# A change to a kernel

A Trainium2 kernel in raw Bass. Each change is traced through the code before it is run; then its result is given, and at the end why.

## The inputs

From the reference program:

~~~python
D_MODEL = 1024
BATCH = 1
SEQ = 512
DEPTH = 2
DEC_BATCH = 8
DEC_SEQ = 1
PAST_LEN = 2048
PAGE_SIZE = 128
N_BRANCH = 4
BRANCH_WIDTH = D_MODEL // 2
SC_CONV_W = 3
CF_CONV_W = 31
N_HEADS = 8
N_KV_HEADS = 2
HEAD_DIM = 64
GROUP = N_HEADS // N_KV_HEADS
WINDOW = 128
ATTN_BLOCK = 128
ROPE_THETA = 10000.0
GLA_HEADS = 4
GLA_DK = 64
GLA_DV = BRANCH_WIDTH // GLA_HEADS
GLA_GATE_RANK = 16
GLA_GATE_NORM = 16.0
GLA_CHUNK = 64
D_FF = -(-8 * D_MODEL // (3 * 256)) * 256
NEG_INF = -1e30
RMS_EPS = 1e-6
LN_EPS = 1e-5
IN_SPLITS = (BRANCH_WIDTH, BRANCH_WIDTH, BRANCH_WIDTH,
             BRANCH_WIDTH, BRANCH_WIDTH,
             N_HEADS * HEAD_DIM, N_KV_HEADS * HEAD_DIM, N_KV_HEADS * HEAD_DIM,
             GLA_HEADS * GLA_DK, GLA_HEADS * GLA_DK, GLA_HEADS * GLA_DV,
             GLA_HEADS * GLA_DV, GLA_GATE_RANK,
             N_BRANCH * D_MODEL)
IN_WIDTH = sum(IN_SPLITS)
IN_SPLIT_POINTS = tuple(int(s) for s in np.cumsum(IN_SPLITS)[:-1])
~~~

The reference program's inputs, by name, type and shape:

~~~text
x_prompt: float32 [1, 512, 1024]
x_sample: float32 [8, 1, 1024]
cache_swa_k: float32 [2, 8, 128, 2, 64]
cache_swa_v: float32 [2, 8, 128, 2, 64]
state_sconv: float32 [2, 8, 2, 512]
state_cconv: float32 [2, 8, 30, 512]
state_gla: float32 [2, 8, 4, 64, 128]
norm_mix: float32 [2, 1024]
w_in: float32 [2, 1024, 8976]
conv_short: float32 [2, 3, 512]
conv_conf: float32 [2, 31, 512]
conv_conf_b: float32 [2, 512]
conf_ln_g: float32 [2, 512]
conf_ln_b: float32 [2, 512]
q_norm: float32 [2, 64]
k_norm: float32 [2, 64]
attn_sinks: float32 [2, 8]
w_gla_gate: float32 [2, 16, 256]
b_gla_gate: float32 [2, 256]
gla_norm: float32 [2, 128]
w_branch: float32 [2, 4, 512, 1024]
w_out: float32 [2, 1024, 1024]
norm_ffn: float32 [2, 1024]
w_ffn_in: float32 [2, 1024, 5632]
w_ffn_out: float32 [2, 2816, 1024]
~~~

## The kernel

This version passes the check below. Parts that the changes do not touch are left out, as marked.

~~~python
from contextlib import ExitStack
import numpy as np
import concourse.bass as bass
from concourse import mybir
F32 = mybir.dt.float32
F32R = mybir.dt.float32r
BF16 = mybir.dt.bfloat16
U32 = mybir.dt.uint32
ALU = mybir.AluOpType
ACT = mybir.ActivationFunctionType
AX = mybir.AxisListType.X
P = 128
D_MODEL = 1024
SEQ = 512
DEPTH = 2
NS = 8
T = SEQ + NS
TH = T // 2
BW = 512
KD = D_MODEL // P
KB = BW // P
HEAD = 64
GROUP = 4
NKV = 2
WIN = 128
NQ = NS * NKV * GROUP
CHUNK = 64
NCHUNK = SEQ // CHUNK
NBLK = SEQ // P
D_FF = 2816
FC = D_FF // P
FA = 12
FB = FC - FA
W1, W2 = 3, 31
RMS_EPS, LN_EPS = 1e-6, 1e-5
NEG = -1e30
C_SCH, C_SCB, C_SCC, C_CFA, C_CFB = 0, 512, 1024, 1536, 2048
C_AQ, C_AK, C_AV, C_GQ, C_GK, C_GV, C_GG, C_GA, C_GATE = 2560, 3072, 3200, 3328, 3584, 3840, 4352, 4864, 4880
SLOTS = []
def _add(kind, *chunks):
    for c in chunks:
        SLOTS.append((kind, c))
# ... lines 43 to 52 left out
def _gate_steps(r):
    for half in range(2):
        _add(("gate", r), *range(4 * half, 4 * half + 4))
        _add(("branch", r), *range(4 * half, 4 * half + 4))
# ... lines 57 to 65 left out
NSLOT = len(SLOTS)
FIRST = {}
for _n, _k in enumerate(SLOTS):
    FIRST.setdefault(_k[0], _n)
S_AQ, S_AV, S_SCH, S_GATE_A, S_GQ, S_GA, S_GATE_C, S_GATE_B, S_GATE_D = (
    FIRST[k] for k in ("aq", "av", "sch", ("gate", 0), "gq", "ga", ("gate", 2), ("gate", 1), ("gate", 3)))
TILE_OF = []
# ... lines 73 to 83 left out
TILES_MIX = _t
TILE_LEN = [1024] * TILES_MIX
for _t in TILE_OF[S_GA][0]:
    TILE_LEN[_t] = 512
LAST_USE = {t: n for n, (ts, _) in enumerate(TILE_OF) for t in ts}
TILE_LEN += [1024] * 2
UNITS_MIX = TILES_MIX // 2
UNITS_O = KD // 2
UNITS = UNITS_MIX + UNITS_O + FA + KD + FB + KD
N_O = NSLOT
# ... lines 94 to 97 left out
T_O = TILES_MIX
T_F1A = T_O + KD
T_F2A = T_F1A + 2 * FA
T_F1B = T_F2A + 2 * KD
T_F2B = T_F1B + 2 * FB
ATT = [S_AV + n for n in (7, 9, 11, 13, 19, 21, 24, 28)]
SATT = S_AV + 4
G_VT, G_Z, G_KDT, G_U = S_GA + 1, S_GA + 3, S_GA + 9, S_GA + 12
LN0 = S_GA + 14
G_A = [S_GA + 18 + 2 * b for b in range(NBLK)]
G_S = [S_GA + 27, S_GA + 29]
G_N = S_GA + 32
TAPS = [(c, w) for w in range(W2) for c in (0, 1)] + [(2, w) for w in range(W2)]
TAPS_AT = {}
_left = len(TAPS)
for _first, _last, _m in ((4, 7, 3), (8, 9, 4), (10, 17, 2), (20, 23, 1), (29, 29, 2), (30, 33, 1), (34, 37, 2),
                          (38, 41, 1), (42, 53, 3)):
    for _n in range(_first, _last + 1):
# ... lines 116 to 118 left out
PAR = {}
# ... lines 120 to 124 left out
NPAR = _at
CST = {}
# ... lines 127 to 131 left out
NCST = _at
def constants():
# ... lines 134 to 138 left out
    ang = np.tile(ang.T, (4, 1))
    q = np.arange(P)
    def put(name, v):
        a, b = CST[name]
        c[:v.shape[0], a:b] = v
# ... lines 144 to 161 left out
    scanm = np.tile(((tt % CHUNK != 0) & (tt < SEQ)).astype(np.float32), (P, 1))
    return c, glam, scanm
def build(nc, wt, xt, gm, par, cst, glam_d, scan_d, kc, vc, scst, ccst, gst,
          yt, o_sc, o_scs, o_cc, o_ccs, o_k, o_ks, o_v, o_vs, o_g, o_gs):
    ctx = ExitStack()
    with ctx:
        at = [2048]
        def place(name, shape, dt=F32, offset=None):
            size = int(np.prod(shape[1:])) * mybir.dt.size(dt)
            off = at[0] if offset is None else offset
            if offset is None:
                at[0] += (size + 31) // 32 * 32
            return nc.alloc_sbuf_tensor_at(name, list(shape), dt, offset=off)
        SL = T * 4
# ... lines 176 to 188 left out
        ssum = place("ssum", [P, T])
# ... lines 190 to 199 left out
        cfu = place("cfu", [P, KB, W2 - 1 + SEQ])
        gqz = place("gqz", [P, 2, NS, 2 * NS + 2], offset=cfu_at + NS * P * 4)
        cacc = place("cacc", [P, KB, T])
# ... lines 203 to 212 left out
        s0 = [place("s0", [P, NS, P], offset=base + 6 * SL), place("s1", [P, NS, P], offset=cfu_at)]
# ... lines 214 to 234 left out
        def sm(a, b, rows=P):
            return small[0:rows, a:b]
# ... lines 237 to 244 left out
        def cst_(name, rows=P):
            a, b = CST[name]
            return cs[0:rows, a:b]
        def par_(name, i=0, n=1, rows=P):
            a = PAR[name][0] + i
            return pr[0:rows, a:a + n]
        cosm, sinm, ident, ones = cst_("cos"), cst_("sin"), cst_("ident"), cst_("ones")
        acc = ctx.enter_context(nc.psum_tensor("acc", [P, 2, 2, 512], F32))
        m4 = ctx.enter_context(nc.psum_tensor("m4", [P, 4, 512], F32))
        def acc_of(slot):
            return acc[:, slot, :, 0:TH]
        def flat(t):
            return t[:].rearrange("p a n -> p (a n)")
        def halves(ap):
            return ap.rearrange("p (a n) -> p a n", a=2)
        def m_halves(b):
            return m4[:, b:b + 2, 0:TH]
        def column(t, j):
            if isinstance(j, int):
                return t[:, j]
            return t[:, bass.ds(j, 1)].rearrange("p a n -> p (a n)")
        sems = []
        def sem(name):
            s = ctx.enter_context(nc.semaphore(name))
            sems.append(s)
            return s
# ... lines 271 to 274 left out
        names = """hi_done lo_done acc_done acc_out
# ... lines 276 to 278 left out
            qk_sq qk_ss qk_ln qk_rn qk_n qk_rot qk_out
            qz_zero gqz_zero v_t v_copied s_q s_scores s_sub s_exp s_p s_t s_tc s_pv s_out
            a_s a_max a_exp a_p a_t a_tc a_o a_out
            gv_t gv_c g_z g_abs g_log g_scan g_e1 g_e2 g_gap g_e3 g_prep g_kdt g_kdc g_u g_state
            ln_sum ln_xc ln_sq ln_var ln_r ln_y ln_e ln_o
            ga_a ga_m ga_o ga_out gs_v gs_mm gs_s gs_q gs_o gs_t gs_g gqz_done gn_sq gn_mm gn_r gn_o
            h_x h_e h_r h_t h_h h_hi h_lo conv_done conv3_done qk_r cf_written sc_written sc_o mg_done add_done gg_done sh_out ss_sq vec_order act_order pool_order""".split()
        s = {n: sem(n) for n in names}
        last_sem, first_sem = sems[-1], sems[0]
        class Steps:
            def __init__(self, eng, order):
                self.eng, self.order, self.count = eng, order, {}
            def __call__(self, ins, name=None):
                name = name or self.order
                self.count[name] = self.count.get(name, 0) + 1
                ins.then_inc(s[name], 1)
                self.last = name, self.count[name]
                return self.last
            def settled(self):
                self.need(self.last)
            def need(self, *points):
                for name, value in points:
                    self.eng.wait_ge(s[name], value)
        with nc.Block() as block:
            @block.sync
            def _(sp):
                for k in range(2):
                    ks = slice(k * KD // 2, (k + 1) * KD // 2)
                    sp.dma_start(x[:, ks], xt[:, ks]).then_inc(s[("x_in", "x_in2")[k]], 16)
                sp.dma_start(raw[:, 0], wt[0]).then_inc(raw_in[0], 16)
                sp.dma_start(raw[:, 1], wt[1]).then_inc(raw_in[1], 16)
                sp.dma_start(cs[:], cst).then_inc(cst_in, 16)
                sp.dma_start(glam[:], glam_d).then_inc(cst_in, 16)
                sp.dma_start(scanm[:], scan_d).then_inc(cst_in, 16)
                sp.dma_start(yt, xt).then_inc(y_out, 16)
                sp.wait_ge(raw_in[1], 16)
            @block.scalar
            def _(a):
# ... lines 317 to 319 left out
                for k in range(KD):
# ... lines 321 to 324 left out
                    if k >= 2:
                        a.wait_ge(s["ss_done"], k - 1)
                    nc.scalar.activation(tmp[:, k % 2], x[:, k], ACT.Square).then_inc(s["ss_sq"], 1)
                a.wait_ge(raw_in[0], 16)
                for t in range(2):
# ... lines 330 to 332 left out
            def _(dve):
                nc.vector.memset(small[:], 0.0)
                dve.wait_ge(s["gm_in"], 16)
                for k in range(KD):
                    dve.wait_ge(s["xhi_done"], k + 1)
                    nc.vector.scalar_tensor_tensor(out=xlo[:, k], in0=x[:, k], scalar=gmix[:, k:k + 1],
                                                   in1=xhi[:, k].bitcast(F32), op0=ALU.mult, op1=ALU.subtract)
                    dve.wait_ge(s["ss_sq"], k + 1)
                    if k == 0:
                        nc.vector.tensor_copy(ssum[:], tmp[:, 0]).then_inc(s["ss_done"], 1)
                    else:
                        dve.wait_ge(s["ss_done"], k)
                        nc.vector.tensor_tensor(ssum[:], ssum[:], tmp[:, k % 2], ALU.add).then_inc(s["ss_done"], 1)
                for t in range(2):
                    dve.wait_ge(s["hi_done"], t + 1)
# ... lines 348 to 350 left out
        with nc.Fori(0, DEPTH) as layer:
            with nc.Block() as block:
                @block.sync
                def _(sp):
                    def unit(u, e, width):
                        if not (isinstance(u, int) and u == 2):
                            sp.wait_ge(s["lo_done"], u * 2 - 4)
                        sp.dma_start(raw[:, e, 0:width], wt[bass.ds(layer * UNITS + u, 1), :, 0:width]
                                     .rearrange("a p n -> (a p) n")).then_inc(raw_in[e], 16)
                    def units(first, last, width):
                        with sp.Fori(0, (last - first) // 2) as i:
                            for e in range(2):
                                unit(i * 2 + (first + e), e, width)
# ... lines 364 to 373 left out
                def _(pe):
                    def product(out, a_hi, a_lo, b_hi, b_lo, first, last):
                        for n, (a, b) in enumerate(((a_lo, b_hi), (a_hi, b_lo), (a_hi, b_hi))):
                            for h in range(2):
                                ins = nc.tensor.matmul(out[:, h], a, b[:, h * TH:h * TH + TH],
                                                       start=first and n == 0, stop=last and n == 2)
                        return ins
                    def tile_ready(t):
                        if not (isinstance(t, int) and t < 2):
                            pe.wait_ge(s["lo_done"], t - 1)
                    def sum_over_channels(bank, operands, name, k_ready=None):
                        n = len(operands)
                        for k, o in enumerate(operands):
                            for h in range(2):
                                ins = nc.tensor.matmul(m4[:, bank + h, 0:TH], ones, o[:, h * TH:h * TH + TH],
                                                       start=k == 0, stop=k == n - 1)
                        ins.then_inc(s[name], 1)
                    def side(n):
# ... lines 392 to 485 left out
                                for h in range(2):
                                    ins = nc.tensor.matmul(m4[:, 2 * p + h, 0:TH], par_("wg", p * P, P, 16),
                                                           tmp[0:16, 2, h * TH:h * TH + TH], start=True, stop=True)
                            ins.then_inc(s["g_z"], 1)
                        if n == G_KDT:
                            pe.wait_ge(s["g_prep"], 2)
                            for b in range(NBLK):
                                for p in range(2):
                                    o = (b % 2) * 256 + p * P
                                    nc.tensor.transpose(m4[:, b // 2, o:o + P], gb[:, p, b * P:b * P + P], ident)
                            for p in range(2):
                                nc.tensor.transpose(m4[0:NS, 2, p * P:p * P + P], gb[:, p, SEQ:T], ident)
                            for h in range(4):
                                ins = nc.tensor.transpose(m4[0:NS, 3, h * P:h * P + P], gv[:, h, SEQ:T], ident)
                            ins.then_inc(s["g_kdt"], 1)
                        if n == G_U:
                            pe.wait_ge(s["g_kdc"], 1)
                            for c in range(NCHUNK):
                                r = slice((c % 2) * CHUNK, (c % 2) * CHUNK + CHUNK)
                                for h in range(4):
                                    o = ((c // 2) % 2) * 256 + (h // 2) * P
                                    ins = nc.tensor.matmul(
                                        m4[(h % 2) * HEAD:(h % 2) * HEAD + HEAD, (c % 2) * 2 + c // 4, o:o + P],
                                        kdt[r, c // 2, h * HEAD:h * HEAD + HEAD], vtok[r, c // 2, h * P:h * P + P],
                                        start=True, stop=True)
                            ins.then_inc(s["g_u"], 1)
                        if n == LN0:
                            pe.wait_ge(s["g_state"], 1)
                            pe.wait_ge(s["conv_done"], 1)
                            pe.wait_ge(s["conv3_done"], 1)
                            sum_over_channels(0, [cacc[:, c] for c in range(KB)], "ln_sum")
                        if n == LN0 + 2:
                            pe.wait_ge(s["ln_sq"], 1)
                            sum_over_channels(0, [cfu[:, c, 0:T] for c in range(KB)], "ln_var")
                        for b in range(NBLK):
                            if n == G_A[b] + 1:
                                pe.wait_ge(s["ga_m"], b + 1)
                                if b:
                                    pe.wait_ge(s["ga_out"], b)
                                for h in range(4):
# ... lines 526 to 535 left out
                                        ins = nc.tensor.matmul(m4[:, 2 + hh, o:o + CHUNK], sh[r, ch - 1, p],
                                                               gq[r, p, t0:t0 + CHUNK], start=False, stop=cc == 1)
                                ins.then_inc(s["ga_o"], 1)
                        for b in range(NBLK):
                            if n == G_A[b]:
                                if b == 0:
                                    pe.wait_ge(s["ln_r"], 1)
                                else:
                                    pe.wait_ge(s["ga_m"], b)
                                for p in range(2):
                                    for hh in range(2):
                                        r = slice(hh * HEAD, hh * HEAD + HEAD)
                                        ins = nc.tensor.matmul(m4[:, hh, p * P:p * P + P], gk[r, p, b * P:b * P + P],
                                                               gq[r, p, b * P:b * P + P], start=True, stop=True)
                                ins.then_inc(s["ga_a"], 1)
                        for p in range(2):
                            if n == G_S[p]:
                                pe.wait_ge(s["gs_v"], p + 1)
                                pe.wait_ge(s[f"s{p}_in"], 16)
                                if p == 0:
                                    pe.wait_ge(s["ga_out"], NBLK)
                                else:
                                    pe.wait_ge(s["gs_s"], 1)
# ... lines 559 to 615 left out
                    def whole(n, t, e, bh, bl, ready=None, first=0):
                        pe.wait_ge(s["acc_out"], n - 1)
                        tile_ready(t)
                        ts = (e + first) % 4
                        for k in range(KD):
                            if ready is not None:
                                pe.wait_ge(s[ready], k + 1)
                            w = slice(k * P, k * P + P)
                            ins = product(acc_of(e % 2), whi[:, ts, w], wlo[:, ts, w], bh[:, k], bl[:, k],
                                          k == 0, k == KD - 1)
                        ins.then_inc(s["acc_done"], 1)
# ... lines 627 to 643 left out
                    def ffn_in(n0, t0, count, first_half):
                        whole(n0, t0, 0, xhi, xlo, "xlo_done" if first_half else None, t0)
                        if first_half:
                            pe.wait_ge(s["ss_done"], KD)
                            sum_over_channels(0, [ssum], "ss_mm")
                        for e in range(1, 4):
                            whole(n0 + e, t0 + e, e, xhi, xlo, None, t0)
                        with pe.Fori(1, count // 2) as i:
                            for e in range(4):
                                whole(i * 4 + (n0 + e), i * 4 + (t0 + e), e, xhi, xlo, None, t0)
                    def ffn_out(n0, t0, count, before):
                        half = count // 2
                        def chunk(n, t, e, ready):
                            pe.wait_ge(s["acc_out"], n - 1)
                            tile_ready(t + 1)
                            for k in range(count):
                                if ready:
                                    pe.wait_ge(s["h_lo"], before + k + 1)
                                ts = (2 * e + k // half + t0) % 4
                                w = slice((k % half) * P, (k % half) * P + P)
                                ins = product(acc_of(e), whi[:, ts, w], wlo[:, ts, w], hhi[:, k], hlo[:, k],
                                              k == 0, k == count - 1)
                            ins.then_inc(s["acc_done"], 1)
# ... lines 667 to 676 left out
                def _(a):
                    st = Steps(a, "act_order")
                    def act(out, in_, func=ACT.Copy, name=None, **kw):
                        return st(nc.scalar.activation(out, in_, func, **kw), name)
                    def load(out, in_, name):
                        a.dma_start(out, in_).then_inc(s[name], 16)
                    def of(d):
                        n = len(d.shape)
                        v = d[bass.ds(layer, 1)]
                        names = " ".join("abcdef"[:n - 1])
                        return v.rearrange(f"z {names} -> (z a) {' '.join('bcdef'[:n - 2])}")
                    def hi(e, ts, length, count=None, free=None, off=0):
                        if count is not None:
                            a.wait_ge(raw_in[e], count)
                        if free is not None:
                            a.wait_ge(s["acc_done"], free)
                        nc.scalar.activation(whi[:, ts, 0:length], raw[:, e, off:off + length], ACT.Copy)\
                            .then_inc(s["hi_done"], 1)
                    def mix_hi(t):
                        hi((t // 2) % 2, t % 4, TILE_LEN[t], 16 * (t // 4) if t % 2 == 0 and t >= 4 else None,
                           LAST_USE[t - 4] + 1 if t >= 4 else None, (t % 2) * 1024)
                    def rsqrt(out, in_, scale, eps, first, last):
                        st.need(act(out, in_, ACT.Ln, first, scale=scale, bias=eps))
                        act(out.rearrange("p a n -> p (a n)"), out.rearrange("p a n -> p (a n)"), ACT.Exp, last,
                            scale=-0.5)
                    def sigmoid(out, in_, name):
                        st.need(act(out, in_, ACT.Exp, scale=-1.0))
                        st.need(act(out, out, ACT.Ln, bias=1.0))
                        act(out, out, ACT.Exp, name, scale=-1.0)
# ... lines 706 to 714 left out
                    def side(n):
# ... lines 716 to 723 left out
                        if n == S_GATE_A:
                            a.wait_ge(s["sc_written"], KB)
                            load(of(o_sc), scu[:, :, SEQ:SEQ + W1 - 1], "sc_out")
                            load(of(o_scs), scs[:, :, :, 1:W1], "sc_out")
# ... lines 728 to 781 left out
                        for p in range(2):
                            if n == G_Z + 1 + 2 * p:
                                za, ze = gla_tmp(p)
                                a.wait_ge(s["g_abs"], p + 1)
                                st.need(act(ze, ze, ACT.Exp))
                                act(ze, ze, ACT.Ln, "g_log", bias=1.0)
# ... lines 788 to 793 left out
                                act(ze[:, 0:SEQ], ze[:, 0:SEQ], ACT.Exp, "g_e3", scale=1.0 / 16)
                        if n == G_KDT + 1:
                            a.wait_ge(s["g_kdt"], 1)
                            act(kdt[:].rearrange("p (c b) n -> p c (b n)", c=2), m4[:, 0:2])
                            act(kds, m4[0:NS, 2, 0:2 * P])
                            act(vst[:], m4[0:NS, 3], name="g_kdc")
                        if n == LN0:
                            a.wait_ge(s["g_state"], 1)
                            load(o_g_of(), sh[:, NCHUNK - 1], "sh_out")
                        if n == LN0 + 1:
                            a.wait_ge(s["ln_xc"], 1)
                            a.wait_ge(s["cf_out"], 32)
                            for c in range(KB):
                                act(cfu[:, c, 0:T], cacc[:, c], ACT.Square, "ln_sq" if c == KB - 1 else None)
                        if n == LN0 + 3:
                            a.wait_ge(s["ln_var"], 1)
                            rsqrt(halves(tmp[:, 0]), m_halves(0), 1.0 / BW, LN_EPS, None, "ln_r")
                        c = n - (LN0 + 4)
                        if 0 <= c < KB:
                            a.wait_ge(s["ln_y"], c + 1)
                            sigmoid(cfu[:, c, 0:T], cacc[:, c], "ln_e")
                        for b in range(NBLK):
                            if n == G_A[b] + 2:
                                a.wait_ge(s["ga_o"], b + 1)
# ... lines 818 to 821 left out
                        c = n - S_GATE_B
                        if 0 <= c < KB:
                            if c == 0:
                                a.wait_ge(s["acc_done"], S_GATE_B)
                            a.wait_ge(s["ln_o"], c + 1)
                            act(ohi[1][:, c], cacc[:, c], name="o_hi")
                            if c == KB - 1:
                                load(s0[1][:], gst_of(1), "s1_in")
                        for p in range(2):
                            if n == G_S[p] + 2:
                                a.wait_ge(s["gs_q"], p + 1)
                                if p:
                                    a.wait_ge(s["gs_t"], 1)
                                else:
# ... lines 836 to 862 left out
                    def o_g_of():
                        return o_g[bass.ds(layer, 1)].rearrange("z p c n -> (z p) c n")
                    def gst_of(p):
                        return gst[bass.ds(layer, 1), p].rearrange("z p b n -> (z p) b n")
                    def gs_out_of(p):
                        return o_gs[bass.ds(layer, 1), p].rearrange("z p b n -> (z p) b n")
                    def gla_tmp(p):
                        return (tmp[:, 2], ge[:]) if p == 0 else (tmp[:, 0], tmp[:, 1])
                    for n, (kind, c) in enumerate(SLOTS):
# ... lines 872 to 890 left out
                        if kind == "scb":
                            a.wait_ge(s["sc_o"], c + 1)
                            act(ohi[0][:, c], sct[:, c % 2], name="o_hi")
                        if kind == ("branch", 3):
                            a.wait_ge(s["mg_done"], c + 1)
                            act(mhi[:, c], mg[:, c], name="m_hi")
                    assert hi_next[0] == T_O + 2, hi_next
                    def ahead(i, e, c0, rate, length, u0, ts0, off=1024):
                        count = (i + (u0 // 2 + e)) * 16
                        for j in range(2):
                            hi((e + 1) % 2, (ts0 + 2 * e + 2 + j) % 4, length, count if j == 0 else None,
                               (i * (2 * rate) + (c0 + rate * e)) if j == 0 else None, j * off)
# ... lines 903 to 907 left out
                    def ffn_in(n0, t0, count, before, next_len, first_half):
                        def unit(i, e, length):
# ... lines 910 to 917 left out
                            nc.scalar.activation(gt[:, 2 * e + 1], gt[:, 2 * e], ACT.Exp, scale=-1.0)\
                                .then_inc(s["h_x"], 1)
                            a.wait_ge(s["h_x"], j)
                            nc.scalar.activation(gt[:, 2 * e + 1], gt[:, 2 * e + 1], ACT.Ln, bias=1.0)\
                                .then_inc(s["h_r"], 1)
                            a.wait_ge(s["h_r"], j)
                            nc.scalar.activation(gt[:, 2 * e + 1], gt[:, 2 * e + 1], ACT.Exp, scale=-1.0)\
                                .then_inc(s["h_e"], 1)
                            a.wait_ge(s["h_h"], j)
                            nc.scalar.activation(column(hhi, i * 2 + e), gt[:, 2 * e], ACT.Copy).then_inc(s["h_hi"], 1)
                        pairs = count // 2
                        for e in range(2):
# ... lines 930 to 959 left out
                def _(dve):
                    st = Steps(dve, "vec_order")
                    def tt(out, in0, in1, op, name=None):
                        return st(nc.vector.tensor_tensor(out, in0, in1, op), name)
                    def stt(out, in0, scalar, in1, op0, op1, name=None):
                        return st(nc.vector.scalar_tensor_tensor(out=out, in0=in0, scalar=scalar, in1=in1, op0=op0,
                                                                 op1=op1), name)
                    def lo(e, ts, length, t, off=0):
                        dve.wait_ge(s["hi_done"], t - 1)
                        nc.vector.tensor_tensor(wlo[:, ts, 0:length], raw[:, e, off:off + length],
                                                whi[:, ts, 0:length].bitcast(F32), ALU.subtract)\
                            .then_inc(s["lo_done"], 1)
                    def mix_lo(t):
                        lo((t // 2) % 2, t % 4, TILE_LEN[t], t, (t % 2) * 1024)
                    def x_lo(k, gain, count):
                        dve.wait_ge(s["xhi_done"], count)
                        stt(xlo[:, k], x[:, k], gain, xhi[:, k].bitcast(F32), ALU.mult, ALU.subtract,
                            "xlo_done")
                    def split(out, in_, hi_, name, ready):
                        dve.wait_ge(s[ready[0]], ready[1])
                        tt(out, in_, hi_.bitcast(F32), ALU.subtract, name)
                    def out_of(n, dst, name="acc_out"):
                        dve.wait_ge(s["acc_done"], n + 1)
                        return tt(halves(dst), acc_of(n % 2), halves(rstd[:]), ALU.mult, "acc_out")
                    dve.wait_ge(cst_in, 48)
                    zero = [st(nc.vector.memset(cfu[:, :, 0:W2 - 1], 0.0))]
                    dve.wait_ge(s["par_in"], 16)
                    lo_next = [2]
                    tap = [0]
                    tap_points = {}
                    written = {}
                    exp_index, exp_at = {}, {}
                    for n, (kind, c) in enumerate(SLOTS):
                        if kind in ("cfb", "gg") or (isinstance(kind, tuple) and kind[0] == "gate"):
                            exp_index[n] = len(exp_index) + 1
                            exp_at[kind, c] = exp_index[n]
                    adds = [0]
                    def gla_tmp(p):
                        return (tmp[:, 2], ge[:]) if p == 0 else (tmp[:, 0], tmp[:, 1])
                    def side(n):
                        if SLOTS[n - 1][0] == "gg":
                            c = SLOTS[n - 1][1]
                            dve.wait_ge(s["e_done"], exp_index[n - 1])
                            tt(gg[:, c], gg[:, c], tmp[:, c % 2], ALU.mult, "gg_done")
                        c = n - (S_AQ + 4)
                        if 0 <= c < 5:
                            v = q[:, c] if c < GROUP else kt[:]
                            dve.wait_ge(s["qk_r"], c + 1)
                            if c:
                                st.need(("qk_out", c))
# ... lines 1010 to 1116 left out
                                    if c == 0:
                                        last[p] = st(nc.vector.tensor_copy(sh[:, 0, p], u))
                                    else:
                                        st.need(last[p])
                                        last[p] = stt(sh[:, c, p], sh[:, c - 1, p], gdec[p][:, c:c + 1], u, ALU.mult,
                                                      ALU.add, "g_state" if end else None)
                        if n == LN0:
                            dve.wait_ge(s["conv_in"], 32)
                            for c in range(KB):
                                w = par_("cc", c * W2, W2).unsqueeze(1).broadcast_to([P, NS, W2])
                                prod = tmp[:, c % 2, 0:NS * W2].rearrange("p (b w) -> p b w", b=NS)
                                st.need(tt(prod, cfs[:, c], w, ALU.mult))
                                st.need(st(nc.vector.reduce_sum(cacc[:, c, SEQ:T], prod, AX)))
                                st(nc.vector.tensor_scalar(cacc[:, c, SEQ:T], cacc[:, c, SEQ:T], par_("ccb", c), None,
                                                           ALU.add), "conv_done" if c == KB - 1 else None)
                        if n == LN0 + 1:
                            dve.wait_ge(s["ln_sum"], 1)
                            for c in range(KB):
                                stt(halves(cacc[:, c]), m_halves(0), -1.0 / BW, halves(cacc[:, c]), ALU.mult, ALU.add,
                                    "ln_xc" if c == KB - 1 else None)
                        c = n - (LN0 + 3)
                        if 0 <= c < KB:
                            dve.wait_ge(s["ln_r"], 1)
                            st.need(stt(cacc[:, c], cacc[:, c], par_("lng", c), tmp[:, 0], ALU.mult, ALU.mult))
                            st(nc.vector.tensor_scalar(cacc[:, c], cacc[:, c], par_("lnb", c), None, ALU.add), "ln_y")
                        c = n - (LN0 + 5)
                        if 0 <= c < KB:
                            dve.wait_ge(s["ln_e"], c + 1)
                            tt(cacc[:, c], cacc[:, c], cfu[:, c, 0:T], ALU.mult, "ln_o")
                        for b in range(NBLK):
                            if n == G_A[b] + 1:
                                dve.wait_ge(s["ga_a"], b + 1)
# ... lines 1149 to 1158 left out
                        for p in range(2):
                            if n == G_S[p] - (1 - p):
                                if p == 0:
                                    dve.wait_ge(s["ga_o"], NBLK)
                                    dve.wait_ge(s["gqz_zero"], 1)
                                    for pp in range(2):
# ... lines 1165 to 1300 left out
                    def ahead(i, e, length, t0, j, off=1024):
                        lo((e + 1) % 2, (t0 + 2 * e + 2 + j) % 4, length, i * 4 + (t0 + 2 * e + 2 + j), j * off)
# ... lines 1303 to 1308 left out
                    def ffn_in(n0, t0, count, before, next_len, first_half):
                        def unit(i, e, length):
# ... lines 1311 to 1316 left out
                            if before or not (isinstance(i, int) and i == 0):
                                dve.wait_ge(s["h_lo"], i * 2 + (e + before - 1))
                            nc.vector.tensor_tensor(halves(t), acc_of(0), halves(rstd[:]), ALU.mult)\
                                .then_inc(s["acc_out"], 1)
                            ahead(i, e, length, t0, 0, off)
                            dve.wait_ge(s["h_e"], j)
                            nc.vector.tensor_tensor(t, t, r, ALU.mult).then_inc(s["h_t"], 1)
                            ahead(i, e, length, t0, 1, off)
                            dve.wait_ge(s["acc_done"], i * 4 + (n0 + 2 * e + 2))
                            dve.wait_ge(s["h_t"], j)
                            nc.vector.tensor_tensor(halves(r), acc_of(1), halves(rstd[:]), ALU.mult)\
                                .then_inc(s["acc_out"], 1)
                            dve.wait_ge(s["acc_out"], i * 4 + (n0 + 2 * e + 2))
                            nc.vector.tensor_tensor(t, t, r, ALU.mult).then_inc(s["h_h"], 1)
                            dve.wait_ge(s["h_hi"], j)
                            nc.vector.tensor_tensor(column(hlo, i * 2 + e), t, column(hhi, i * 2 + e).bitcast(F32),
                                                    ALU.subtract).then_inc(s["h_lo"], 1)
                        pairs = count // 2
                        for e in range(2):
# ... lines 1336 to 1343 left out
                        def chunk(i, e, length, off):
                            for j in range(2):
                                ahead(i, e, length, t0, j, off)
                            dve.wait_ge(s["acc_done"], i * 2 + (n0 + e + 1))
                            xj = column(x, i * 2 + e)
                            nc.vector.tensor_tensor(halves(xj), halves(xj), acc_of(e), ALU.add)\
                                .then_inc(s["acc_out"], 1)
# ... lines 1351 to 1369 left out
                def _(g):
                    st = Steps(g, "pool_order")
                    g.wait_ge(s["vs_in"], 16)
                    nc.gpsimd.memset(qz[:], 0.0).then_inc(s["qz_zero"], 1)
                    g.wait_ge(s["cf_written"], KB)
                    g.wait_ge(s["ss_mm"], 1)
                    g.wait_ge(s["par_in"], 16)
                    c = KB - 1
                    st(nc.gpsimd.tensor_scalar(cacc[:, c, 0:SEQ], cfu[:, c, 0:SEQ], par_("cc", c * W2), par_("ccb", c),
                                               ALU.mult, ALU.add))
                    for w in range(1, W2):
                        st.settled()
                        st(nc.gpsimd.tensor_scalar(ssum[:, 0:SEQ], cfu[:, c, w:w + SEQ], par_("cc", c * W2 + w), None,
                                                   ALU.mult))
                        st.settled()
                        st(nc.gpsimd.tensor_tensor(cacc[:, c, 0:SEQ], cacc[:, c, 0:SEQ], ssum[:, 0:SEQ], ALU.add),
                           "conv3_done" if w == W2 - 1 else None)
                    for n, (kind, c) in enumerate(SLOTS):
                        if kind in (("branch", 2), ("branch", 1)):
                            g.wait_ge(s["acc_out"], n + 1)
                            st(nc.gpsimd.tensor_tensor(mg[:, c], mg[:, c], gt[:, c % 4], ALU.add), "add_done")
                        if n == LN0 + 9:
                            g.wait_ge(s["ln_o"], KB)
                            nc.gpsimd.memset(gqz[:], 0.0).then_inc(s["gqz_zero"], 1)
                    def square_add(g, xj, e, done):
                        nc.gpsimd.tensor_tensor(tmp[:, e], xj, xj, ALU.mult).then_inc(s["ss_sq"], 1)
                        g.wait_ge(s["ss_sq"], done + 1)
                        g.wait_ge(s["ss_done"], done)
                        nc.gpsimd.tensor_tensor(ssum[:], ssum[:], tmp[:, e], ALU.add).then_inc(s["ss_done"], 1)
                    for j in range(KD):
                        g.wait_ge(s["acc_out"], N_O + j + 1)
                        if j == 0:
                            nc.gpsimd.tensor_tensor(tmp[:, 0], x[:, 0], x[:, 0], ALU.mult).then_inc(s["ss_sq"], 1)
                            g.wait_ge(s["ss_sq"], 1)
                            nc.gpsimd.tensor_copy(ssum[:], tmp[:, 0]).then_inc(s["ss_done"], 1)
                        else:
                            square_add(g, x[:, j], j % 2, j)
                    g.wait_ge(s["acc_out"], N_F2B + 1)
                    nc.gpsimd.tensor_tensor(tmp[:, 0], x[:, 0], x[:, 0], ALU.mult).then_inc(s["ss_sq"], 1)
                    g.wait_ge(s["ss_sq"], KD + 1)
                    nc.gpsimd.tensor_copy(ssum[:], tmp[:, 0]).then_inc(s["ss_done"], 1)
                    g.wait_ge(s["acc_out"], N_F2B + 2)
                    square_add(g, x[:, 1], 1, KD + 1)
# ... lines 1413 to 1419 left out
            def _(sp):
                sp.wait_ge(y_out, DEPTH * KD * 16 + 16)
def lay_out(inputs):
# ... lines 1423 to 1432 left out
    def tile(w, cols, k0, k1):
        return w[k0 * P:k1 * P][:, cols].reshape(k1 - k0, P, P).transpose(1, 0, 2).reshape(P, -1)
# ... lines 1435 to 1464 left out
    def put(name, v, rows=P):
        a, b = PAR[name]
        par[:, 0:rows, a:b] = v
    def cols(v, n):
        return v.reshape(DEPTH, n, P).transpose(0, 2, 1)
# ... lines 1470 to 1475 left out
    put("qn", np.tile(f["q_norm"], (1, NKV))[:, :, None])
    put("kn", np.tile(f["k_norm"], (1, NKV))[:, :, None])
    put("sink", np.broadcast_to(f["attn_sinks"][:, None, :], (DEPTH, P, NKV * GROUP)))
    put("sink64", np.tile(f["attn_sinks"], (1, NS))[:, :, None], NS * NKV * GROUP)
# ... lines 1480 to 1495 left out
_OUTS = [("yt", (P, KD, T)), ("o_sc", (DEPTH, P, KB, W1 - 1)), ("o_scs", (DEPTH, P, KB, NS, W1 - 1)),
# ... lines 1497 to 1499 left out
def kernel(**inputs):
# ... lines 1501 to 1504 left out
    ins = [nc.dram_tensor("in_" + k, list(v.shape), mybir.dt.from_np(v.dtype), kind="ExternalInput").ap()
           for k, v in arrays.items()]
    outs = [nc.dram_tensor(k, list(shape), F32, kind="ExternalOutput").ap() for k, shape in _OUTS]
# ... lines 1508 to 1511 left out
    def channels(v, *axes):
        v = np.moveaxis(np.moveaxis(v, 2, -1), 1, -1)
        return v.reshape(*v.shape[:-2], BW)
# ... lines 1515 to 1525 left out
~~~

## The check

Each version is built for the chip and then run in the instruction-level simulator with its race detector on. The run must end, and the outputs must be finite and agree with the reference within bounds. A version can fail by a data race, a semaphore race, a deadlock, NaN or inf, wrong values, a read of memory that it has not written, or a refusal by the build. The simulator fills memory that was never written with NaN and refuses most reads of bytes that still belong to an earlier tile.

## Change 1, to the kernel above

~~~diff
--- before.py
+++ after.py
@@ -103,10 +103,10 @@
 ATT = [S_AV + n for n in (7, 9, 11, 13, 19, 21, 24, 28)]
 SATT = S_AV + 4
 G_VT, G_Z, G_KDT, G_U = S_GA + 1, S_GA + 3, S_GA + 9, S_GA + 12
-LN0 = S_GA + 14
-G_A = [S_GA + 18 + 2 * b for b in range(NBLK)]
-G_S = [S_GA + 27, S_GA + 29]
-G_N = S_GA + 32
+LN_CONV, LN_SUM, LN_XC, LN_VAR, LN_Y = S_GA + 4, S_GA + 5, S_GA + 8, S_GA + 10, S_GA + 12
+G_A = [S_GA + n for n in (14, 16, 20, 22)]
+G_S = [S_GA + 25, S_GA + 27]
+G_N = S_GA + 29
 TAPS = [(c, w) for w in range(W2) for c in (0, 1)] + [(2, w) for w in range(W2)]
 TAPS_AT = {}
 _left = len(TAPS)
@@ -282,7 +282,7 @@
             gv_t gv_c g_z g_abs g_log g_scan g_e1 g_e2 g_gap g_e3 g_prep g_kdt g_kdc g_u g_state
             ln_sum ln_xc ln_sq ln_var ln_r ln_y ln_e ln_o
             ga_a ga_m ga_o ga_out gs_v gs_mm gs_s gs_q gs_o gs_t gs_g gqz_done gn_sq gn_mm gn_r gn_o
-            h_x h_e h_r h_t h_h h_hi h_lo conv_done conv3_done qk_r cf_written sc_written sc_o mg_done add_done gg_done sh_out ss_sq vec_order act_order pool_order""".split()
+            h_x h_e h_r h_t h_h h_hi h_lo conv_done ln_add qk_r cf_written sc_written sc_o mg_done add_done gg_done sh_out ss_sq vec_order act_order pool_order""".split()
         s = {n: sem(n) for n in names}
         last_sem, first_sem = sems[-1], sems[0]
         class Steps:
@@ -489,6 +489,7 @@
                             ins.then_inc(s["g_z"], 1)
                         if n == G_KDT:
                             pe.wait_ge(s["g_prep"], 2)
+                            pe.wait_ge(s["ln_xc"], 1)
                             for b in range(NBLK):
                                 for p in range(2):
                                     o = (b % 2) * 256 + p * P
@@ -500,6 +501,7 @@
                             ins.then_inc(s["g_kdt"], 1)
                         if n == G_U:
                             pe.wait_ge(s["g_kdc"], 1)
+                            pe.wait_ge(s["ln_r"], 1)
                             for c in range(NCHUNK):
                                 r = slice((c % 2) * CHUNK, (c % 2) * CHUNK + CHUNK)
                                 for h in range(4):
@@ -509,14 +511,14 @@
                                         kdt[r, c // 2, h * HEAD:h * HEAD + HEAD], vtok[r, c // 2, h * P:h * P + P],
                                         start=True, stop=True)
                             ins.then_inc(s["g_u"], 1)
-                        if n == LN0:
-                            pe.wait_ge(s["g_state"], 1)
-                            pe.wait_ge(s["conv_done"], 1)
-                            pe.wait_ge(s["conv3_done"], 1)
-                            sum_over_channels(0, [cacc[:, c] for c in range(KB)], "ln_sum")
-                        if n == LN0 + 2:
-                            pe.wait_ge(s["ln_sq"], 1)
-                            sum_over_channels(0, [cfu[:, c, 0:T] for c in range(KB)], "ln_var")
+                        if n == LN_SUM:
+                            pe.wait_ge(s["g_abs"], 1)
+                            pe.wait_ge(s["ln_add"], 1)
+                            sum_over_channels(0, [ssum], "ln_sum")
+                        if n == LN_VAR:
+                            pe.wait_ge(s["g_kdc"], 1)
+                            pe.wait_ge(s["ln_add"], 2)
+                            sum_over_channels(0, [ssum], "ln_var")
                         for b in range(NBLK):
                             if n == G_A[b] + 1:
                                 pe.wait_ge(s["ga_m"], b + 1)
@@ -539,7 +541,7 @@
                         for b in range(NBLK):
                             if n == G_A[b]:
                                 if b == 0:
-                                    pe.wait_ge(s["ln_r"], 1)
+                                    pe.wait_ge(s["g_state"], 1)
                                 else:
                                     pe.wait_ge(s["ga_m"], b)
                                 for p in range(2):
@@ -797,18 +799,18 @@
                             act(kdt[:].rearrange("p (c b) n -> p c (b n)", c=2), m4[:, 0:2])
                             act(kds, m4[0:NS, 2, 0:2 * P])
                             act(vst[:], m4[0:NS, 3], name="g_kdc")
-                        if n == LN0:
+                        if n == G_U + 2:
                             a.wait_ge(s["g_state"], 1)
                             load(o_g_of(), sh[:, NCHUNK - 1], "sh_out")
-                        if n == LN0 + 1:
+                        if n == LN_XC:
                             a.wait_ge(s["ln_xc"], 1)
                             a.wait_ge(s["cf_out"], 32)
                             for c in range(KB):
                                 act(cfu[:, c, 0:T], cacc[:, c], ACT.Square, "ln_sq" if c == KB - 1 else None)
-                        if n == LN0 + 3:
+                        if n == LN_VAR + 1:
                             a.wait_ge(s["ln_var"], 1)
                             rsqrt(halves(tmp[:, 0]), m_halves(0), 1.0 / BW, LN_EPS, None, "ln_r")
-                        c = n - (LN0 + 4)
+                        c = n - (LN_Y + 1)
                         if 0 <= c < KB:
                             a.wait_ge(s["ln_y"], c + 1)
                             sigmoid(cfu[:, c, 0:T], cacc[:, c], "ln_e")
@@ -825,8 +827,9 @@
                                 a.wait_ge(s["acc_done"], S_GATE_B)
                             a.wait_ge(s["ln_o"], c + 1)
                             act(ohi[1][:, c], cacc[:, c], name="o_hi")
-                            if c == KB - 1:
-                                load(s0[1][:], gst_of(1), "s1_in")
+                        if n == LN_Y + KB + 2:
+                            a.wait_ge(s["ln_o"], KB)
+                            load(s0[1][:], gst_of(1), "s1_in")
                         for p in range(2):
                             if n == G_S[p] + 2:
                                 a.wait_ge(s["gs_q"], p + 1)
@@ -983,7 +986,6 @@
                         return tt(halves(dst), acc_of(n % 2), halves(rstd[:]), ALU.mult, "acc_out")
                     dve.wait_ge(cst_in, 48)
                     zero = [st(nc.vector.memset(cfu[:, :, 0:W2 - 1], 0.0))]
-                    dve.wait_ge(s["par_in"], 16)
                     lo_next = [2]
                     tap = [0]
                     tap_points = {}
@@ -997,6 +999,8 @@
                     def gla_tmp(p):
                         return (tmp[:, 2], ge[:]) if p == 0 else (tmp[:, 0], tmp[:, 1])
                     def side(n):
+                        if n == 4:
+                            dve.wait_ge(s["par_in"], 16)
                         if SLOTS[n - 1][0] == "gg":
                             c = SLOTS[n - 1][1]
                             dve.wait_ge(s["e_done"], exp_index[n - 1])
@@ -1120,7 +1124,7 @@
                                         st.need(last[p])
                                         last[p] = stt(sh[:, c, p], sh[:, c - 1, p], gdec[p][:, c:c + 1], u, ALU.mult,
                                                       ALU.add, "g_state" if end else None)
-                        if n == LN0:
+                        if n == LN_CONV:
                             dve.wait_ge(s["conv_in"], 32)
                             for c in range(KB):
                                 w = par_("cc", c * W2, W2).unsqueeze(1).broadcast_to([P, NS, W2])
@@ -1129,17 +1133,17 @@
                                 st.need(st(nc.vector.reduce_sum(cacc[:, c, SEQ:T], prod, AX)))
                                 st(nc.vector.tensor_scalar(cacc[:, c, SEQ:T], cacc[:, c, SEQ:T], par_("ccb", c), None,
                                                            ALU.add), "conv_done" if c == KB - 1 else None)
-                        if n == LN0 + 1:
+                        if n == LN_XC:
                             dve.wait_ge(s["ln_sum"], 1)
                             for c in range(KB):
                                 stt(halves(cacc[:, c]), m_halves(0), -1.0 / BW, halves(cacc[:, c]), ALU.mult, ALU.add,
                                     "ln_xc" if c == KB - 1 else None)
-                        c = n - (LN0 + 3)
+                        c = n - LN_Y
                         if 0 <= c < KB:
                             dve.wait_ge(s["ln_r"], 1)
                             st.need(stt(cacc[:, c], cacc[:, c], par_("lng", c), tmp[:, 0], ALU.mult, ALU.mult))
                             st(nc.vector.tensor_scalar(cacc[:, c], cacc[:, c], par_("lnb", c), None, ALU.add), "ln_y")
-                        c = n - (LN0 + 5)
+                        c = n - (LN_Y + 2)
                         if 0 <= c < KB:
                             dve.wait_ge(s["ln_e"], c + 1)
                             tt(cacc[:, c], cacc[:, c], cfu[:, c, 0:T], ALU.mult, "ln_o")
@@ -1383,12 +1387,26 @@
                                                    ALU.mult))
                         st.settled()
                         st(nc.gpsimd.tensor_tensor(cacc[:, c, 0:SEQ], cacc[:, c, 0:SEQ], ssum[:, 0:SEQ], ALU.add),
-                           "conv3_done" if w == W2 - 1 else None)
+                           None)
+                    def add_chunks(of_chunk):
+                        for c in range(1, KB):
+                            tgt = ssum[:] if c > 1 else of_chunk(0)
+                            st(nc.gpsimd.tensor_tensor(ssum[:], tgt, of_chunk(c), ALU.add),
+                               "ln_add" if c == KB - 1 else None)
+                            if c < KB - 1:
+                                st.settled()
+                    g.wait_ge(s["conv_done"], 1)
+                    st.settled()
+                    add_chunks(lambda c: cacc[:, c])
                     for n, (kind, c) in enumerate(SLOTS):
+                        if n == LN_XC + 1:
+                            g.wait_ge(s["ln_sq"], 1)
+                            g.wait_ge(s["ln_sum"], 1)
+                            add_chunks(lambda c: cfu[:, c, 0:T])
                         if kind in (("branch", 2), ("branch", 1)):
                             g.wait_ge(s["acc_out"], n + 1)
                             st(nc.gpsimd.tensor_tensor(mg[:, c], mg[:, c], gt[:, c % 4], ALU.add), "add_done")
-                        if n == LN0 + 9:
+                        if n == LN_Y + KB + 2:
                             g.wait_ge(s["ln_o"], KB)
                             nc.gpsimd.memset(gqz[:], 0.0).then_inc(s["gqz_zero"], 1)
                     def square_add(g, xj, e, done):
~~~

### Trace

1. The diff in order.
   - Slot constants: the LN0 family becomes LN_CONV +4, LN_SUM +5, LN_XC +8, LN_VAR +10, LN_Y +12 (all relative to S_GA). G_A becomes +14, 16, 20, 22; G_S +25, 27; G_N +29.
   - Semaphores: `conv3_done` goes, `ln_add` comes.
   - PE: G_KDT also waits `ln_xc`. G_U also waits `ln_r`. Both LN sums read `ssum` into m4 banks 0 and 1. G_A[0] waits `g_state`.
   - ACT: `sh` store at G_U+2 = +14, Square at +8, rsqrt at +11, sigmoids at +13..16, `s0[1]` load at +18.
   - DVE: `par_in` wait moves into `side(4)`; conv tail at +4 (tmp 0/1, cacc), centring at +8, ln_y at +12..15, ln_o at +14..17.
   - Pool: `add_chunks` into `ssum` twice; `gqz` memset at +18.

2. Names and counts. Is any `conv3_done` wait left? The one printed wait, in the PE's LN0 block, is removed, and its increment becomes `None`, so the step counts on `pool_order`. `ln_add` is in `names`. In each call c runs 1, 2, 3, and only c = 3 is named, so the count is 1 after the first call and 2 after the second. The PE waits for 1, then 2. These agree.

3. First Pool sum. c = 1 is `ssum = cacc0 + cacc1`, then `settled()`; c = 2 adds cacc2, then `settled()`; c = 3 adds cacc3 and raises `ln_add`. Before it, `g.wait_ge(s["conv_done"], 1)` and `st.settled()` close the DVE tail and Pool's last tap. Could `ssum` still be in use by the PE's first-layer-step sum? Pool already waited `ss_mm` before its taps overwrote it. Are columns 512..519 of `ssum` and cacc defined? The DVE conv tail writes `cacc[:, c, SEQ:T]` for all four chunks before `conv_done`, and the first add writes all T columns of `ssum`. The taps of chunks 0 to 2 total 93. The ranges offer 4·3+2·4+8·2+4·1+2+4·1+4·2+4·1+12·3 = 94, so they end by slot 53. Whether 53 lies before S_GA+4 depends on slot lines that are left out; a DVE tap after `conv_done` would be a fault, but the printed lines do not show one.

4. Operands. The Pool adds read and write SBUF only; the Trainium skill's PSUM page bars GpSimd from PSUM, and none is touched. `sum_over_channels(0, [ssum], ...)` has n = 1, so k = 0 has both start and stop for each half, which is 260 columns in banks 0 and 1. It is the same form as the `ss_mm` call, with a [128, 520] operand of the same dtype.

5. m4 banks 0 and 1, followed in slot order.
   - G_Z (+3) writes all four banks, p = 0 in banks 0 and 1. LN_SUM (+5) waits `g_abs` 1. The DVE reader of z is left out; by its name that count marks the end of p = 0's reading. p = 1 occupies banks 2 and 3, so DVE reading those does not meet the PE here.
   - G_KDT (+9) writes banks 0..3. It now waits `ln_xc`, raised by the last of four DVE reads of `m_halves(0)`.
   - LN_VAR (+10) waits `g_kdc`, on the third of three ACT copies of banks 0..3. The PSUM page states ScalarE is strict FIFO, so the first two precede it.
   - G_U (+12) waits `ln_r`, raised by the Exp after `st.need` on the Ln that read the banks.
   - G_A[0] (+14) waits `g_state`, which needs `g_u` data and so follows G_U. `ln_r` is already implied.
   Each new writer has its wait on the previous reader.

6. Could the loop of waits close on itself? DVE +4 raises `conv_done` after `conv_in`. Pool then raises `ln_add` 1. PE +5 raises `ln_sum`. DVE +8 raises `ln_xc`; ACT +8 raises `ln_sq`. Pool's loop at +9 waits `ln_sq` and `ln_sum`, and raises `ln_add` 2. PE +10 raises `ln_var`; ACT +11 raises `ln_r`; DVE +12 and PE +12 go on. Every arrow leads to the same or a later slot. Does Pool's earlier slot work block it? Its additions only wait `acc_out` of their own slot, and an addition at slot +9 or later stands after the `LN_XC + 1` test. The LN_XC test on ACT comes textually after the GLA lines. The DVE slot of `g_abs` 1 is left out; ACT's own use of it is at G_Z+1 = +4, consistent with no cycle.

7. The later end. ACT +13 waits `ln_y` 1, from DVE +12; DVE +14 waits `ln_e` 1; the last is ACT +16 (`ln_y` 4 from DVE +15), then DVE +17. ACT +18 waits `ln_o` 4 and only then loads `s0[1]` over cfu. Pool +18 waits the same before clearing `gqz`, which starts NS·P·4 = 4096 bytes after cfu_at. The two ranges are adjacent, not overlapping. Pool's own reads of cfu ended before `ln_add` 2, so they precede `ln_var`, `ln_r` and `ln_o`. DVE +24 waits `gqz_zero` and four `ga_o`, the last issued at +23. G_S[1] on PE waits `s1_in`, now issued earlier.

8. `ssum` and cfu the second time. Does Pool overwrite `ssum` while the PE still reads it? `g.wait_ge(s["ln_sum"], 1)` closes that. Does ACT's Square overwrite cfu while Pool's chunk-3 taps read it? Those taps precede `ln_add` 1, then `ln_sum`, then `ln_xc`, for which ACT waits; `cf_out` 32 guards the store. Does DVE centre cacc while Pool sums it? The same chain orders it. The post-mix `ssum` rewrite waits `acc_out` of N_O, which the in-order PE reaches after `ln_var`.

9. tmp 0 and 1 at +4. The products go to `tmp[:, c % 2]`, and each is consumed under `st.need` before chunk c + 2 writes again. Who else owns those buffers then? `gla_tmp(1)` does, with ACT's p = 1 part at G_Z+3 = +6; the DVE part is left out, but the same engine's earlier conv has finished its reads. The gg gates also pass through `tmp[:, c % 2]`, consumed at the top of `side(n)` for slot n − 1. If gg slots lie at +1..+4, the gg slot at +4 would have ACT write tmp 1 near these products; whether that write follows depends on slot order and on where DVE calls `side` relative to `out_of`, both left out. This suspicion stays open. The later user, rsqrt into tmp 0 at +11, is after `ln_var`, `g_kdc`, `g_kdt` and `g_prep` 2, so the GLA chain has released it.

10. `par_in`. The first DVE printed uses are taps, the earliest in slot 4, after the moved wait if taps are issued from `side`. Pool has its own wait. The tap issue lines are left out, so this rests on the constant 4 equalling the first range's start. A par use on DVE in slots 0..3 is not shown.

11. Weighing. The new PSUM order, the Pool reductions and the slot chain mostly close on printed lines; the DVE reader behind `g_abs` 1 and the tap issue lines are left out. The riskiest new access is Pool's rewrite of `ssum` under the PE's first sum, closed by the `ln_sum` wait. What remains open is the conv products in tmp 0/1 at +4 against gg's gate values, a possible data race that no printed line establishes, and to a smaller degree taps or par reads in left-out lines. The forecast is that the version passes, with a race as the main alternative.

Verdict before the run: it passes the check (chance of passing: 69 in 100).

### Result

The version passed the check.

## Why change 1 passed

A near version failed with a data race:

~~~text
PsumBankConflict: PSUM bank conflict (core 0): PE WRITE(m4) and the earlier DVE READ(m4) both use PSUM bank 4, partitions 0-31, and nothing orders them: the earlier instruction is DVE instruction #428 and engine PE is only synchronized with DVE instructions through #424.
[cut]
~~~

From that version to this one:

~~~diff
--- before.py
+++ after.py
@@ -490,4 +490,5 @@
                         if n == G_KDT:
                             pe.wait_ge(s["g_prep"], 2)
+                            pe.wait_ge(s["ln_xc"], 1)
                             for b in range(NBLK):
                                 for p in range(2):
@@ -986,5 +987,4 @@
                     dve.wait_ge(cst_in, 48)
                     zero = [st(nc.vector.memset(cfu[:, :, 0:W2 - 1], 0.0))]
-                    dve.wait_ge(s["par_in"], 16)
                     lo_next = [2]
                     tap = [0]
@@ -1000,4 +1000,6 @@
                         return (tmp[:, 2], ge[:]) if p == 0 else (tmp[:, 0], tmp[:, 1])
                     def side(n):
+                        if n == 4:
+                            dve.wait_ge(s["par_in"], 16)
                         if SLOTS[n - 1][0] == "gg":
                             c = SLOTS[n - 1][1]
~~~

The narrowest place is m4's banks 0 and 1 between the first LayerNorm sum and the `G_KDT` transposes. The change moves the sum to `LN_SUM` (+5). DVE reads it at `LN_XC` (+8) in four operations on `m_halves(0)`, the last raising `ln_xc`. At `G_KDT` (+9) PE transposes into `m4[:, b // 2, o:o + P]`, which is bank 0 for b = 0 and 1. PE's own order says nothing about DVE, so `pe.wait_ge(s["ln_xc"], 1)` is what orders the reads before the write.

The near version lacks that line at `G_KDT`. Its message has a PE write of m4 against an earlier DVE read, with PE synchronized only through DVE #424 while the read is #428. `acc` fills four banks and is allocated first, so the message's PSUM bank 4 is probably m4 bank 0. The pair is therefore likely the transposes and a centring read; the message gives no source lines. `g_prep` 2 evidently did not cover it.

The message supplies the ordering rule. The Trainium skill's PSUM page adds that two engines in one bank and quadrant at once raise `PSUM_COLLISION`, and it asks for semaphore guards by bank. In the kernel before the change the LayerNorm block came at S_GA + 14, after `G_KDT` and `G_U`, with a wait on `g_state`. Behaviour of the near version on a chip: not run.

The trace in hindsight. The forecast was right. Step 5 decided it: it followed banks 0 and 1 in slot order and named `ln_xc`, "raised by the last of four DVE reads", as the release for `G_KDT`. The near version's failure supports that line.



Step 11 put the largest risk elsewhere, on Pool's rewrite of `ssum`; its `ln_sum` wait does order that rewrite, but the near version broke in the bank that step 5 traced. The simulator run reported no fault for step 9's `tmp` 0/1 doubt, step 3's tap end or step 10's `par_in` move. Those three steps, the `g_abs` reader in step 5, and step 7's "now issued earlier" for `s1_in` rested partly on left-out lines.

To carry over. When a PSUM sum is moved ahead of other work in the same banks, find the next PE writer of each bank and check that it waits on the last read by the other engine.
